# Two-expert weighted combine: splitting the first group's compute and store, and moving the tail weights' load

A Trainium2 kernel in Tile, reviewed for correctness before it was run.

## The reference

~~~python
import numpy as np
def setup_inputs():
    batch, seq, hidden, n_experts, k = 16, 1024, 512, 8, 2
    return {
        "expert_outputs": np.random.randn(batch, seq, k, hidden).astype(np.float32),
        "combine_weights": np.random.randn(batch, seq, k).astype(np.float32),
    }
def reference(expert_outputs: np.ndarray, combine_weights: np.ndarray) -> np.ndarray:
    weights = combine_weights[..., np.newaxis]
    return np.sum(expert_outputs * weights, axis=2).astype(np.float32)
import numpy as _np_drawn
_drawn = setup_inputs
def setup_inputs():
    _np_drawn.random.seed(221528362)
    return _drawn()
~~~

## The kernel before

This version passed the check below.

~~~python
from contextlib import ExitStack
import concourse.bass as bass
import concourse.tile as tile
from concourse import bass_utils, mybir
from concourse._compat import with_exitstack
@with_exitstack
def kernel_body(
    ctx: ExitStack,
    tc: tile.TileContext,
    expert_outputs: bass.AP,
    combine_weights: bass.AP,
    out: bass.AP,
):
    nc = tc.nc
    b, s, k, h = expert_outputs.shape
    assert k == 2
    n = b * s
    P = nc.NUM_PARTITIONS
    per = n // P
    assert per * P == n
    J, LAST = 12, 8
    main = per - LAST
    assert main % J == 0
    eo = expert_outputs.rearrange("b s k h -> (b s) (k h)")
    cw = combine_weights.rearrange("b s k -> (b s) k")
    o = out.rearrange("b s h -> (b s) h")
    def rows(x):
        a = x[0 : P * main, :].rearrange("(p t) f -> p t f", p=P)
        b = x[P * main : n, :].rearrange("(p t) f -> p t f", p=P)
        return lambda t, c: a[:, t : t + c, :] if t < main else b[:, t - main : t - main + c, :]
    eo, cw, o = rows(eo), rows(cw), rows(o)
    dt = mybir.dt.float32
    mult = mybir.AluOpType.mult
    add = mybir.AluOpType.add
    copy = mybir.ActivationFunctionType.Copy
    last = main // J
    wpool = ctx.enter_context(tc.tile_pool(name="w", bufs=1))
    ipool = ctx.enter_context(tc.tile_pool(name="in", bufs=4))
    wt = wpool.tile([P, per * k], dt)
    for t, c in ((0, main), (main, LAST)):
        nc.scalar.dma_start(
            out=wt[:, k * t : k * (t + c)].rearrange("p (t k) -> p t k", k=k), in_=cw(t, c)
        )
    warm = wpool.tile([P, 1], dt)
    nc.scalar.activation(out=warm, in_=nc.const_aps.tensor(1.0, (P, 1), dt), func=copy)
    for g in range(last + 1):
        et = ipool.tile([P, J, k * h], dt)
        ot = et.rearrange("p j f -> p (j f)")[:, 0 : J * h].rearrange("p (j f) -> p j f", f=h)
        t0, c = g * J, J if g < last else LAST
        for a, m in ((0, 2), (2, c - 2)) if g == 0 else ((0, c),):
            nc.sync.dma_start(
                out=et[:, a : a + m],
                in_=eo(t0 + a, m),
                max_dma_last_dim=k * h * 4 if g + a == 0 else None,
            )
        if g < last - 1:
            wb = wt[:, g * J * k : (g + 1) * J * k].unsqueeze(2).to_broadcast([P, J * k, h])
            ek = et.rearrange("p j (k h) -> p (j k) h", k=k)
            nc.vector.tensor_tensor(out=ek, in0=ek, in1=wb, op=mult)
            nc.vector.tensor_tensor(out=ot, in0=et[:, :, 0:h], in1=et[:, :, h : 2 * h], op=add)
            nc.scalar.dma_start(out=o(t0, c), in_=ot)
            continue
        for i in range(c):
            t = t0 + i
            nc.scalar.activation(
                out=et[:, i, 0:h], in_=et[:, i, 0:h], func=copy, scale=wt[:, 2 * t : 2 * t + 1]
            )
            if g == last:
                nc.vector.scalar_tensor_tensor(
                    out=ot[:, i, :],
                    in0=et[:, i, h : 2 * h],
                    scalar=wt[:, 2 * t + 1 : 2 * t + 2],
                    in1=et[:, i, 0:h],
                    op0=mult,
                    op1=add,
                )
        if g < last:
            w1 = wt.rearrange("p (t k) -> p t k", k=k)[:, t0 : t0 + c, 1:2]
            x1 = et[:, :, h : 2 * h]
            nc.vector.tensor_tensor(out=x1, in0=x1, in1=w1.to_broadcast([P, c, h]), op=mult)
            nc.vector.tensor_tensor(out=ot, in0=et[:, :, 0:h], in1=x1, op=add)
        nc.sync.dma_start(out=o(t0, c), in_=ot[:, 0:c])
_INS = ['expert_outputs', 'combine_weights']
_OUTS = [((16, 1024, 512), 'float32')]
def kernel(**inputs):
    import numpy as _np
    import concourse.bacc as _bacc
    import concourse.tile as _tile
    from concourse import mybir as _mybir
    from concourse.bass_utils import run_bass_kernel_spmd as _run
    nc = _bacc.Bacc("TRN2", target_bir_lowering=False, num_devices=1)
    arrays, args = {}, []
    for name in _INS:
        a = _np.ascontiguousarray(inputs[name])
        if a.dtype.kind in "iu":
            a = a.astype(_np.int64)
        arrays[f"in_{name}_dram"] = a
        args.append(nc.dram_tensor(f"in_{name}_dram", a.shape, _mybir.dt.from_np(a.dtype), kind="ExternalInput").ap())
    for i, (shape, dtype) in enumerate(_OUTS):
        dt = _mybir.dt.from_np(_np.dtype(dtype))
        args.append(nc.dram_tensor(f"out_{i}_dram", shape, dt, kind="ExternalOutput").ap())
    with _tile.TileContext(nc) as tc:
        kernel_body(tc, *args)
    r = _run(nc, [arrays], core_ids=[0])
    got = tuple(r.results[0][f"out_{i}_dram"] for i in range(len(_OUTS)))
    return got[0]
~~~

## The change

The kernel streams token rows through four 48 KiB buffers, scales the two expert rows of each token by its weights, adds them and stores the sum from the front of the same buffer. This version starts the output stream sooner. The first two token rows of group 0 are combined on ScalarE and VectorE as soon as their small load lands and are stored on their own, while the other ten rows follow the bulk path. The small load of the last eight rows' weights leaves the head of the scalar queue and is issued on the sync queue after the load of group 3.

~~~diff
--- before.py
+++ after.py
@@ -36,30 +36,51 @@
     last = main // J
     wpool = ctx.enter_context(tc.tile_pool(name="w", bufs=1))
     ipool = ctx.enter_context(tc.tile_pool(name="in", bufs=4))
     wt = wpool.tile([P, per * k], dt)
-    for t, c in ((0, main), (main, LAST)):
-        nc.scalar.dma_start(
+    def weights(q, t, c):
+        q.dma_start(
             out=wt[:, k * t : k * (t + c)].rearrange("p (t k) -> p t k", k=k), in_=cw(t, c)
         )
+    weights(nc.scalar, 0, main)
     warm = wpool.tile([P, 1], dt)
     nc.scalar.activation(out=warm, in_=nc.const_aps.tensor(1.0, (P, 1), dt), func=copy)
     for g in range(last + 1):
         et = ipool.tile([P, J, k * h], dt)
-        ot = et.rearrange("p j f -> p (j f)")[:, 0 : J * h].rearrange("p (j f) -> p j f", f=h)
+        ot = et.rearrange("p j (k h) -> p (j k) h", k=k)
         t0, c = g * J, J if g < last else LAST
         for a, m in ((0, 2), (2, c - 2)) if g == 0 else ((0, c),):
             nc.sync.dma_start(
                 out=et[:, a : a + m],
                 in_=eo(t0 + a, m),
                 max_dma_last_dim=k * h * 4 if g + a == 0 else None,
             )
+        if g == 3:
+            weights(nc.sync, main, LAST)
         if g < last - 1:
-            wb = wt[:, g * J * k : (g + 1) * J * k].unsqueeze(2).to_broadcast([P, J * k, h])
-            ek = et.rearrange("p j (k h) -> p (j k) h", k=k)
+            a = 0
+            if g == 0:
+                a = 2
+                for i in range(a):
+                    nc.scalar.activation(
+                        out=et[:, i, 0:h], in_=et[:, i, 0:h], func=copy, scale=wt[:, 2 * i : 2 * i + 1]
+                    )
+                    nc.vector.scalar_tensor_tensor(
+                        out=ot[:, i, :],
+                        in0=et[:, i, h : 2 * h],
+                        scalar=wt[:, 2 * i + 1 : 2 * i + 2],
+                        in1=et[:, i, 0:h],
+                        op0=mult,
+                        op1=add,
+                    )
+                nc.scalar.dma_start(out=o(t0, a), in_=ot[:, 0:a], max_dma_last_dim=h * 4)
+            wb = wt[:, (t0 + a) * k : (t0 + c) * k].unsqueeze(2).to_broadcast([P, (c - a) * k, h])
+            ea = et[:, a:c]
+            ek = ea.rearrange("p j (k h) -> p (j k) h", k=k)
+            oa = ot[:, 2 * a : a + c]
             nc.vector.tensor_tensor(out=ek, in0=ek, in1=wb, op=mult)
-            nc.vector.tensor_tensor(out=ot, in0=et[:, :, 0:h], in1=et[:, :, h : 2 * h], op=add)
-            nc.scalar.dma_start(out=o(t0, c), in_=ot)
+            nc.vector.tensor_tensor(out=oa, in0=ea[:, :, 0:h], in1=ea[:, :, h : 2 * h], op=add)
+            nc.scalar.dma_start(out=o(t0 + a, c - a), in_=oa)
             continue
         for i in range(c):
             t = t0 + i
             nc.scalar.activation(
@@ -77,9 +98,9 @@
         if g < last:
             w1 = wt.rearrange("p (t k) -> p t k", k=k)[:, t0 : t0 + c, 1:2]
             x1 = et[:, :, h : 2 * h]
             nc.vector.tensor_tensor(out=x1, in0=x1, in1=w1.to_broadcast([P, c, h]), op=mult)
-            nc.vector.tensor_tensor(out=ot, in0=et[:, :, 0:h], in1=x1, op=add)
+            nc.vector.tensor_tensor(out=ot[:, 0:c], in0=et[:, :, 0:h], in1=x1, op=add)
         nc.sync.dma_start(out=o(t0, c), in_=ot[:, 0:c])
 _INS = ['expert_outputs', 'combine_weights']
 _OUTS = [((16, 1024, 512), 'float32')]
 def kernel(**inputs):
~~~

## The check

The check is the build for the chip, then a run in the instruction-level simulator with its race detector on. The run must end, and the outputs must be finite and agree with the reference within bounds. The ways it can end:

A. it passes
B. a data race: two accesses to the same memory (SBUF, PSUM or DRAM) that nothing orders, a PSUM bank conflict among them
C. a semaphore race: a wait that different increments can meet, or an increment or clear that is not ordered with a wait and can change what the wait sees
D. deadlock or hang: instructions wait on each other for ever, whether the build finds the cycle, the simulator stops, or the run times out
E. NaN or inf turns up in an output or on the way
F. wrong values: finite, but they differ from the reference by more than the check allows
G. a read of memory that was never written or still holds another tile's data, or an access out of bounds
H. the build refuses the kernel: no space, an operand or instruction that the hardware rules do not allow, or a check of the builder such as low-precision accumulation
I. the chip stops the program with an error

## The review, before the run

Sizes: `per` = 128, `main` = 120 and `last` = 10. Groups 0 to 9 hold 12 rows and group 10 holds 8. Each `et` takes 12·1024·4 = 48 KiB per partition, so four take 192 KiB. `wt` and `warm` add little, and the footprint is unchanged.

**New `ot` view.** `et.rearrange("p j (k h) -> p (j k) h", k=k)` is [P, 24, 512]. Entry i starts at flat element 512·i, exactly where the old view put it. Uses that need 8 or 12 entries now slice: `ot[:, 0:c]` in groups 9 and 10, and `oa` elsewhere. No [24]-long operand meets a [12]-long one.

**Group 0, rows 0 and 1.**
- Row 0: the activation scales elements 0–511. The fused op reads 512–1023 and 0–511 and writes 0–511.
- Row 1: the activation scales 1024–1535. The fused op reads 1536–2047 and 1024–1535 and writes 512–1023. Those bytes are the second operand of row 0, read by the earlier op on the same engine.
- The second activation does not touch what the first fused op uses.
- The store reads `ot[:, 0:a]`, elements 0–1023. Tile sees the overlap with both fused writes and waits for them.
- Group 10 already used this pattern in the passing version.

**Group 0, rows 2 to 11.** This is the place that deserves the least trust.
- `wb` covers `wt[:, 4:24]`, 20 weights broadcast to [P, 20, 512]. `ek` is `et[:, 2:12]` regrouped to [P, 20, 512], so the shapes match.
- `oa = ot[:, 2 * a : a + c]` is entries 4–13, elements 2048–7167. `ea` starts at 2·1024 = 2048, so output and input share a base.
- Output row j is written at 2048 + 512j. Inputs are read at 2048 + 1024j and 512 further on. The write position never passes the read position, the same in-place form as before.
- The early store's bytes, 0–1023, are disjoint from everything the bulk ops write.
- The bulk store goes to `o(2, 10)` and the early one to `o(0, 2)`. These are disjoint DRAM rows that together make the 12.

**Groups 1 to 8.** With a = 0 the expressions reduce to the old ones: 24 weights, `et[:, 0:12]`, `ot[:, 0:12]`. The name `a` left over from the load loop is reset by `a = 0` before use.

**Tail weights.** `weights(nc.sync, main, LAST)` writes `wt[:, 240:256]` at g == 3. Its only readers are group 10, with 2t from 240 to 255, later in program order, so Tile records the read-after-write. Group 9 ends at column 239. Nothing earlier reads these unwritten columns.

**Deadlock.** If `wt` were tracked as a whole, the late DMA would wait on weight reads of groups 0 to 2. Those depend on loads ahead of it in the sync queue and on the first weight DMA on scalar. The load of group 4 waits for group 0's slot, now released after two stores. Both depend only on loads of group 0, the first weights and compute. No cycle appears.

**Semaphores.** All are generated by Tile. One store is added and one load moves; nothing is hand-counted.

**Legality.** The DMAs stay on SP and ACT, with no cast. `max_dma_last_dim=h * 4` on a two-row store repeats the form of the first load: a limit of one row over two contiguous rows. It is the only new argument use on the scalar queue. If the unit is bytes it splits into 2 KiB runs; if elements it does nothing. GpSimd and PSUM are not involved.

**Numerics.** Everything stays fp32, one product per expert and one add. Rows 0 and 1 use the arithmetic of group 10.

Chances: A 94%, B 1.5%, C 0.5%, D 1%, E 0.3%, F 1%, G 0.5%, H 1%, I 0.2%.

Forecast: A.

## The result

The version passed the check. It also gave the right result on a Trainium2 chip.

## Which parts matter

Each of these was run through the same check:

- the change without its part at lines 48 to 48 (from `ot = et.rearrange("p j f -> p (j f)")[:, 0 : J * h].rearrange("p (j f)`) of the kernel before: was refused by the build ("IndexError: slice (Some(4), Some(14), None) for dimension 1 is out of range [0, 12] for [128, 12, 512] /   line 124, in kernel: kernel_body(tc, *args) /   line 79, in kernel_body: oa = ot[:, 2 * a : a + c]")
- the change without its part at lines 56 to 61 (from `if g < last - 1:`) of the kernel before: was refused by the build ("AssertionError: tensor_tensor free size mismatch: AP[0] has 12288 elements per partition, AP[1] has 6144 elements per partition /   line 104, in kernel: kernel_body(tc, *args) /   line 61, in kernel_body: nc.vector.tensor_tensor(out=ot, in0=et[:, :, 0:h], in1=et[:, :, h : 2 * h], op=add)")

## Why

The change holds because each new slice lands where its neighbours leave room, and because the moved load still precedes its only readers in code.

**The output view and the bulk slice.** `ot = et.rearrange("p j (k h) -> p (j k) h", k=k)` has 24 entries of 512, and input row r starts at entry 2r. In group 0, `a` is 2, so `oa = ot[:, 2 * a : a + c]` is entries 4 to 13, ten rows from element 2048, where `ea` also starts.

Rows 0 and 1 occupy elements 0 to 2047, so the bulk operations share no byte of `et` with the early path. With `a = 0` the slice becomes entries 0 to 11, as before.

The runs with a part left out decide the shapes. With the old 12-entry view the build refused the slice from 4 to 14. With the new view but the old compute block, the build refused the add, with 12288 elements per partition against 6144. The view and its slices therefore have to change together. The slice `ot[:, 0:c]` in group 9's add serves the same purpose; leaving it out was not run.

**The add in place.** For row j of the bulk, the write starts at 2048 + 512j and the reads start at 2048 + 1024j and 512 beyond that. No element is written before its last read if the operation goes in ascending order. An output base later than the input base could overwrite products not yet read (not run).

**Rows 0 and 1.** The fused operation of row 1 writes elements 512 to 1023, which row 0's fused operation reads as `in0`. Code order puts row 0 first, and Tile tracks the overlap. Going through the rows in reverse would destroy that operand (not run). The store of `ot[:, 0:a]` reads both results and so waits for both.

**Weights of the bulk.** `wt[:, (t0 + a) * k : (t0 + c) * k]` is columns 4 to 23 in group 0: 20 weights for 20 half-rows. A slice of the same length starting at `t0 * k` would build and pair every row with the weights two tokens earlier (not run).

**Tail weights.** The load at `g == 3` fills columns 240 to 255. Group 9 ends at column 239, and only group 10 reads beyond it, later in code, so Tile makes those reads wait. Placing the call after group 10's compute would leave those reads on unwritten columns (not run).

**Slots and queues.** There are four buffers and one `et` per trip, so the load of group 4 waits for group 0's slot. The holders are group 0's compute and its two stores on the scalar queue, all earlier in code. They need only group 0's loads and the first weight load, also earlier. In code order the moved load sits between group 3's load and group 4's load on sync, and nothing in groups 0 to 3 needs its data.

**Not settled.** No run isolates the moved load, the early store or its `max_dma_last_dim=h * 4`, nor which unit that argument counts. No timing is shown, so the evidence does not say whether the output stream starts sooner.

## On a chip

A simulator pass leaves open whether VectorE on the chip really reads ahead of its writes in the overlapping add. The Trainium skill's page "VectorE: DVE Perf Modes" gives `tensor_tensor` no two-port mode, the mode in which partly overlapping copies were measured to go wrong, and the reported chip run was right.

## The review in hindsight

The forecast was right. The deciding step was the arithmetic on the place it trusted least: "entries 4–13, elements 2048–7167", sharing a base with `ea` and disjoint from "The early store's bytes, 0–1023", which are element numbers. The refused build with the old view names the same slice, 4 to 14. The remark that no "[24]-long operand meets a [12]-long one" is what the other refused build shows from the opposite side.

Two steps were thinner than they read. "The write position never passes the read position" was supported by the row positions and by likeness to the earlier form; the add also needs ascending element order, which the review does not mention, and `tensor_tensor` having no two-port mode excludes that mode's split order. The phrase "2t from 240 to 255" is loose: 2t runs from 240 to 254, and 2t + 1 reaches 255. Neither affects the conclusion.

## What to carry to other kernels

When a view of a buffer is widened, recount every use of it: here the old view could not hold the new slice, and the old add did not fit the new view, and the build refused both halves alone. When a group is split in an in-place scheme, work out the element base of each output slice against its inputs and against the other part's bytes. For an output that partly overlaps its input, check which VectorE mode the operation can enter, since the Trainium skill's page "VectorE: DVE Perf Modes" reports wrong copies in two-port mode.
